# A change to a kernel

A Trainium2 kernel in Tile for eight cores. Each change is traced through the code before it is run; then its result is given, and at the end why.

## The inputs

From the reference program:

~~~python
D_MODEL = 1024
BATCH = 1
SEQ = 1024
DEPTH = 1
D_MIX = D_MODEL
ATTN_HEADS = 8
HEAD_DIM = 64
D_ATTN = ATTN_HEADS * HEAD_DIM
D_CONV = D_MIX - D_ATTN
CONV_GROUPS = 8
CONV_K = 31
DILATED_PATTERNS = ((128, 1), (512, 4), (2048, 16))
BLK = 128
D_FF = 2816
D_IN = 3 * D_ATTN + 2 * D_CONV
EPS = 1e-6
kernel_name = "hybrid_dilated_attn_conformer_conv_macaron"
_drawn_inputs = setup_float32
def setup_float32(seed: int = 0) -> dict:
    key = jax.random.key(0)
    ks = jax.random.split(key, 20)
    L = DEPTH
    def nrm(k, shape, scale):
        return jax.random.normal(k, shape, jnp.float32) * scale
    def gain(k, shape):
        return 1.0 + 0.02 * jax.random.normal(k, shape, jnp.float32)
    return {
        "x": jax.random.normal(ks[0], (BATCH, SEQ, D_MODEL), jnp.float32),
        "ffn1_norm": gain(ks[1], (L, D_MODEL)),
        "ffn1_w_gate": nrm(ks[2], (L, D_MODEL, D_FF), D_MODEL ** -0.5),
        "ffn1_w_up": nrm(ks[3], (L, D_MODEL, D_FF), D_MODEL ** -0.5),
        "ffn1_w_down": nrm(ks[4], (L, D_FF, D_MODEL), D_FF ** -0.5),
        "mix_norm": gain(ks[5], (L, D_MODEL)),
        "w_in": nrm(ks[6], (L, D_MODEL, D_IN), D_MODEL ** -0.5),
        "q_norm": gain(ks[7], (L, HEAD_DIM)),
        "k_norm": gain(ks[8], (L, HEAD_DIM)),
        "conv_w": nrm(ks[9], (L, CONV_K, D_CONV), CONV_K ** -0.5),
        "conv_b": nrm(ks[10], (L, D_CONV), 0.02),
        "conv_ln_g": gain(ks[11], (L, D_CONV)),
        "conv_ln_b": nrm(ks[12], (L, D_CONV), 0.02),
        "w_out": nrm(ks[13], (L, D_MIX, D_MODEL), D_MIX ** -0.5),
        "ffn2_norm": gain(ks[14], (L, D_MODEL)),
        "ffn2_w_gate": nrm(ks[15], (L, D_MODEL, D_FF), D_MODEL ** -0.5),
        "ffn2_w_up": nrm(ks[16], (L, D_MODEL, D_FF), D_MODEL ** -0.5),
        "ffn2_w_down": nrm(ks[17], (L, D_FF, D_MODEL), D_FF ** -0.5),
    }
def setup_float32(seed=0):
    import zlib
    import numpy as np
    out = dict(_drawn_inputs(seed))
    spreads = {}
    factors = {'ffn1_norm': 6.081,
     'mix_norm': 5.854,
     'q_norm': 8.0,
     'k_norm': 8.0,
     'conv_b': 29.312,
     'conv_ln_g': 47.432,
     'conv_ln_b': 56.912,
     'ffn2_norm': 7.826}
    for name, (base, spread) in spreads.items():
        noise = np.random.default_rng([zlib.crc32(name.encode()), seed]).standard_normal(out[name].shape)
        drawn = base * np.exp(spread * noise) if base else spread * noise
        out[name] = __import__('jax').numpy.asarray(drawn.astype(out[name].dtype))
    for name, factor in factors.items():
        out[name] = (out[name] * factor).astype(out[name].dtype)
    return out
def setup_inputs():
    return {k: jnp.asarray(v).astype(jnp.bfloat16) for k, v in setup_float32(0).items()}
~~~

## The kernel

This version passes the check below.

~~~python
import contextlib
import numpy as np
import ml_dtypes
import concourse.bass as bass
from concourse import mybir
from concourse.replica_groups import get_hbm_peer
B16 = mybir.dt.bfloat16
F32 = mybir.dt.float32
I32 = mybir.dt.int32
ALU = mybir.AluOpType
ACT = mybir.ActivationFunctionType
AX = mybir.AxisListType
EPS = 1e-6
D = 1024
FF = 2816
FH = FF // 2
GROUPS = [list(range(8))]
PAIRS = ("core_a", "core_b")
ALL = ("core_a", "core_b", "hbm")
def input_shard_spec():
    return {
        "x": (None, PAIRS, None),
        "ffn1_w_gate": (None, None, "hbm"),
        "ffn1_w_up": (None, None, "hbm"),
        "ffn1_w_down": (None, "hbm", None),
        "ffn2_w_gate": (None, None, "hbm"),
        "ffn2_w_up": (None, None, "hbm"),
        "ffn2_w_down": (None, "hbm", None),
        "conv_w": (None, None, ALL),
        "conv_b": (None, ALL),
    }
def _mask_table():
    t = np.arange(1024)
    off = 7 - t // 128
    inner = t % 128
    p = np.arange(128)[:, None]
    d = 128 * off + p - inner
    c = ((d >= 0) & (d <= 128)).astype(np.int64)
    c += (d >= 0) & (d <= 512) & (d % 4 == 0)
    c += (d >= 0) & (d <= 2048) & (d % 16 == 0)
    return np.array([1e30, 0.0, -np.log(2.0), -np.log(3.0)])[c].astype(np.float32)
def kernel(tc, ins, outs):
    nc = tc.nc
    out = outs[0]
    mask_d = nc.inline_tensor(_mask_table(), name="mask")
    eye_np = np.eye(128, dtype=np.float32).astype(ml_dtypes.bfloat16)
    eye_d = nc.inline_tensor(eye_np, name="eye")
    eye2_np = np.concatenate([np.eye(64), np.eye(64)], 0).astype(ml_dtypes.bfloat16)
    eye2_d = nc.inline_tensor(eye2_np, name="eye2")
    ET = mybir.EngineType
    with contextlib.ExitStack() as st:
        cpool = st.enter_context(tc.sbuf_pool(name="consts", bufs=1))
        wpool = st.enter_context(tc.sbuf_pool(name="weights", bufs=21))
        apool = st.enter_context(tc.sbuf_pool(name="acts", bufs=1))
        tpool = st.enter_context(tc.sbuf_pool(name="temps", bufs=2))
        psum = st.enter_context(tc.psum_pool(name="psum", bufs=2))
        pst = st.enter_context(tc.psum_pool(name="pst", bufs=4))
        def mm_tile(nm):
            return psum.tile([128, 1024], F32, tag="mm", name=nm)
        def h_tile(nm):
            return psum.tile([128, 512], F32, tag="mm", name=nm)
        def f_tile(nm):
            return pst.tile([128, 512], F32, tag="tp", name=nm)
        def tp_tile(nm):
            return pst.tile([128, 1024], B16, tag="tp", name=nm)
        ident = cpool.tile([128, 128], B16, name="ident")
        nc.scalar.dma_start(out=ident[:], in_=eye_d[:, :])
        vec1 = cpool.tile([8, 128], B16, name="vec1")
        nc.scalar.dma_start(out=vec1[:], in_=ins["ffn1_norm"][0, :].rearrange("(k p) -> k p", p=128))
        pid = nc.sync.partition_id()
        par = nc.sync.snap(pid % 2)
        x_par = apool.tile([128, D], B16, tag="s1", name="x_par")
        x_own = apool.tile([128, D], B16, tag="s2", name="x_own")
        xin = ins["x"]
        nc.sync.dma_start(out=x_par[:], in_=xin[0, bass.ds(128 - par * 128, 128), :])
        nc.sync.dma_start(out=x_own[:], in_=xin[0, bass.ds(par * 128, 128), :])
        mhalf = cpool.tile([128, 2], F32, name="mhalf")
        nc.gpsimd.memset(mhalf[:], -0.5)
        ones = cpool.tile([128, 128], F32, name="ones")
        nc.gpsimd.memset(ones[:], 1.0)
        vecs = cpool.tile([18, 128], B16, name="vecs")
        nc.gpsimd.memset(vecs[:], 0.0)
        for i, nm in ((0, "mix_norm"), (8, "ffn2_norm")):
            nc.gpsimd.dma_start(out=vecs[i : i + 8, :], in_=ins[nm][0, :].rearrange("(k p) -> k p", p=128))
        nc.gpsimd.dma_start(out=vecs[16:17, 0:64], in_=ins["q_norm"][:, :])
        nc.gpsimd.dma_start(out=vecs[17:18, 0:64], in_=ins["k_norm"][:, :])
        loads = {}
        def gate(label, inst):
            tc.add_manual_dep(
                loads[label].ins,
                inst.ins.name,
                mybir.DependencyInfo(mybir.DependencyClass.Sync, mybir.DependencyReason.DATA),
                reason="an exchange goes before this load",
            )
        def load_cols(name, c0, c1, ks):
            w, n = c1 - c0, ks.stop - ks.start
            t = wpool.tile([128, 2048], B16, tag="w", name="w")
            v = t[:, 0 : n * w].rearrange("p (k f) -> p k f", k=n)
            src = ins[name][0, :, :].rearrange("(k p) f -> p k f", p=128)
            loads[name, c0, ks.start] = nc.sync.dma_start(out=v, in_=src[:, ks, c0:c1])
            return v
        def load_rows(name, j0, j1):
            n = j1 - j0
            t = wpool.tile([128, 2048], B16, tag="w", name="w")
            v = t[:, 0 : n * D].rearrange("p (j f) -> p j f", j=n)
            src = ins[name][0, :, :].rearrange("(j p) f -> p j f", p=128)
            loads[name, j0] = nc.sync.dma_start(out=v, in_=src[:, j0:j1, :])
            return v
        ALLK, LO, HI = slice(0, 8), slice(0, 4), slice(4, 8)
        with tc.manual_schedule(engines={ET.SP}):
            f1_g, f1_u = [], []
            for a in range(0, FH, 256):
                b = min(a + 256, FH)
                f1_g.append(load_cols("ffn1_w_gate", a, b, ALLK))
                f1_u.append(load_cols("ffn1_w_up", a, b, ALLK))
            f1_d = [load_rows("ffn1_w_down", a, min(a + 2, 11)) for a in range(0, 11, 2)]
            win = {}
            for i, ks in ((3, LO), (4, LO), (3, HI), (4, HI), (0, LO), (0, HI), (1, LO), (1, HI), (2, LO), (2, HI)):
                win[i, ks.start] = load_cols("w_in", 512 * i, 512 * (i + 1), ks)
            mask = cpool.tile([128, 1024], F32, name="mask")
            convb = cpool.tile([128, 64], B16, name="convb")
            nc.sync.dma_start(out=convb[:], in_=ins["conv_b"][0, :].partition_broadcast(128))
            lng = cpool.tile([128, 512], B16, name="lng")
            nc.sync.dma_start(out=lng[:], in_=ins["conv_ln_g"][0, :].partition_broadcast(128))
            lnb = cpool.tile([128, 512], B16, name="lnb")
            nc.sync.dma_start(out=lnb[:], in_=ins["conv_ln_b"][0, :].partition_broadcast(128))
            nc.sync.dma_start(out=mask[:], in_=mask_d[:, :])
            wout = {j: load_rows("w_out", j, j + 2) for j in (4, 6, 0, 2)}
            f2_c = [(0, 512), (512, 1024), (1024, FH)]
            f2_w = {}
            for a, b in f2_c:
                for ks in (LO, HI):
                    for nm in ("gate", "up"):
                        f2_w[nm, a, ks.start] = load_cols("ffn2_w_" + nm, a, b, ks)
            f2_d = [load_rows("ffn2_w_down", a, min(a + 2, 11)) for a in range(0, 11, 2)]
        recv1 = apool.tile([128, D], B16, name="recv1")
        send1 = apool.tile([128, D], B16, tag="s1", name="send1")
        qk_send = apool.tile([128, 8, 128], B16, name="qk_send")
        qk_recv = apool.tile([128, 8, 128], B16, name="qk_recv")
        v_send = apool.tile([128, 8, 66], B16, name="v_send")
        v_recv = apool.tile([128, 8, 66], B16, name="v_recv")
        glu_send = apool.tile([128, 8, 64], B16, name="glu_send")
        glu_recv = apool.tile([128, 8, 64], B16, name="glu_recv")
        y_send = apool.tile([128, 8, 64], B16, name="y_send")
        y_recv = apool.tile([128, 8, 64], B16, name="y_recv")
        o_send = apool.tile([128, 8, 64], B16, name="o_send")
        o_recv = apool.tile([128, 8, 64], B16, name="o_recv")
        h2x = apool.tile([128, D], B16, name="h2x")
        send2 = [apool.tile([128, 512], B16, name=f"send2_{i}") for i in range(2)]
        recv2 = [apool.tile([128, 512], B16, name=f"recv2_{i}") for i in range(2)]
        NG = 4
        GW = D // NG
        g_send = [apool.tile([128, GW], B16, name=f"g_send{i}") for i in range(NG)]
        g_recv = [apool.tile([128, 8, GW], B16, name=f"g_recv{i}") for i in range(NG)]
        G = apool.tile([128, 1056], B16, name="G")
        A2A = "R P S F -> S P R F"
        gain1 = cpool.tile([128, 8], F32, name="gain1")
        gains = cpool.tile([128, 18], F32, name="gains")
        gqk = cpool.tile([64, 1], F32, name="gqk")
        cdiag = cpool.tile([128, 16, 64], B16, name="cdiag")
        dummy = cpool.tile([128, 1], F32, name="dummy")
        def preload(func):
            nc.scalar.activation(dummy[:], mhalf[:, 0:1], func, scale=0.0)
        def evac_dve(dst, tp, g, ks):
            n = ks.stop - ks.start
            nc.vector.tensor_tensor(
                dst[:, ks, :],
                tp[:, ks.start * 128 : ks.stop * 128].rearrange("p (k t) -> p k t", t=128),
                g[:, ks].unsqueeze(2).broadcast_to([128, n, 128]),
                ALU.mult,
            )
        def evac_act(dst, tp, g, ks):
            for k in range(ks.start, ks.stop):
                nc.scalar.activation(dst[:, k, :], tp[:, k * 128 : (k + 1) * 128], ACT.Copy, scale=g[:, k : k + 1])
        def transposes(tp, src, ks):
            for k in range(ks.start, ks.stop):
                cs = slice(k * 128, (k + 1) * 128)
                nc.tensor.transpose(tp[:, cs], src[:, cs], ident[:])
        shared = [recv1, qk_recv, v_recv, glu_recv, y_recv, o_recv, h2x] + recv2 + g_recv
        with tc.collective(
            replica_groups=GROUPS,
            shared_outs=[t[:] for t in shared],
            sems=9 + NG,
        ) as cc, tc.manual_schedule(engines={ET.PE, ET.DVE, ET.Activation}):
            s_pair, s_qk, s_v, s_glu, s_y, s_o, s_h2 = cc.sems[:7]
            s_r2 = cc.sems[7:9]
            s_g = cc.sems[9:]
            def to_peer(dst, src, sem):
                for arm in tc.SwitchCoreId([ET.Pool], n=128):
                    peer = get_hbm_peer(arm.pa)
                    cc.remote_dma(
                        dst,
                        src,
                        remote_sem=sem,
                        pid=peer.peer_pid,
                        routing_id=peer.peer_routing_id,
                        dma_engine_mask=peer.peer_dma_mask,
                    )
                cc.wait_inc(sem, 16, acquire=[dst])
            tpv = tp_tile("tp_vec1")
            nc.tensor.transpose(tpv[:, 0:8], vec1[:], ident[0:8, 0:8])
            preload(ACT.Silu)
            nc.vector.tensor_copy(gain1[:], tpv[:, 0:8])
            xT = apool.tile([128, 8, 256], B16, tag="a4", name="xT")
            ssx = tpool.tile([128, 2], F32, tag="ss2", name="ssx")
            tpx = []
            for xt in (x_par, x_own):
                for ks in (LO, HI):
                    tp = tp_tile("tp_x")
                    transposes(tp, xt[:, ks.start * 128 : ks.stop * 128], LO)
                    tpx.append(tp)
            junk = tpool.tile([128, D], B16, tag="t2", bufs=4, name="junk")
            nc.scalar.activation(junk[:], x_par[:], ACT.Square, accum_out=ssx[:, 0:1])
            evac_dve(xT[:, LO, 0:128], tpx[0], gain1[:, LO], LO)
            evac_dve(xT[:, HI, 0:128], tpx[1], gain1[:, HI], LO)
            evac_act(xT[:, LO, 128:256], tpx[2], gain1[:, LO], LO)
            evac_dve(xT[:, HI, 128:256], tpx[3], gain1[:, HI], LO)
            junk = tpool.tile([128, D], B16, tag="t2", bufs=4, name="junk")
            nc.scalar.activation(junk[:], x_own[:], ACT.Square, accum_out=ssx[:, 1:2])
            vx = tpool.tile([128, 2], F32, tag="vx", name="vx")
            nc.gpsimd.tensor_scalar(vx[:], ssx[:], 1.0 / D, EPS, ALU.mult, ALU.add)
            rx = tpool.tile([128, 2], F32, tag="rx", name="rx")
            nc.gpsimd.tensor_tensor(rx[:], vx[:], mhalf[:], ALU.pow)
            eye2 = cpool.tile([128, 64], B16, name="eye2")
            nc.gpsimd.dma_start(out=eye2[:], in_=eye2_d[:, :])
            cw_raw = cpool.tile([31, 64], B16, name="cw_raw")
            nc.gpsimd.dma_start(out=cw_raw[:], in_=ins["conv_w"][0, :, :])
            nc.gpsimd.memset(v_send[:], 1.0)
            nc.gpsimd.memset(G[:, 0:32], 0.0)
            nc.gpsimd.memset(G[:, 1052:1056], 0.0)
            dr = tpool.tile([128, 256], F32, tag="dr", bufs=1, name="dr")
            R = apool.tile([128, 256], F32, name="R")
            def row_scales():
                for i in range(2):
                    nc.vector.tensor_scalar(dr[:, 128 * i : 128 * i + 128], ident[:], rx[:, i : i + 1], None, ALU.mult)
                ps = h_tile("ps_r")
                nc.tensor.matmul(ps[:, 0:256], ones[:], dr[:], start=True, stop=True)
                nc.vector.tensor_copy(R[:], ps[:, 0:256])
            def tables():
                tpv = tp_tile("tp_vecs")
                nc.tensor.transpose(tpv[:, 0:18], vecs[:], ident[0:18, 0:18])
                nc.vector.tensor_copy(gains[:], tpv[:, 0:18])
                nc.vector.tensor_scalar(gqk[:], gains[0:64, 16:17], gains[0:64, 17:18], -0.125, ALU.mult, ALU.mult)
                tpw = tp_tile("tp_cw")
                nc.tensor.transpose(tpw[0:64, 0:31], cw_raw[:], ident[0:31, 0:31])
                cwp = cpool.tile([128, 16], F32, name="cwp")
                nc.vector.memset(cwp[:], 0.0)
                even = tpw[0:64, 0:32].rearrange("p (i two) -> p i two", two=2)
                nc.vector.tensor_copy(cwp[0:64, :], even[:, :, 0])
                nc.vector.tensor_copy(cwp[64:128, 0:15], even[:, 0:15, 1])
                nc.vector.tensor_tensor(
                    cdiag[:],
                    eye2[:].unsqueeze(1).broadcast_to([128, 16, 64]),
                    cwp[:].unsqueeze(2).broadcast_to([128, 16, 64]),
                    ALU.mult,
                )
            hT = apool.tile([128, 11, 256], B16, tag="hid", name="hT")
            def gate_up(j):
                ps = f_tile("ps_gu")
                v = ps[:].rearrange("p (two t) -> p two t", two=2)
                o = (j % 2) * 128
                for g, wt in ((0, f1_g[j // 2]), (1, f1_u[j // 2])):
                    for k in range(8):
                        nc.tensor.matmul(v[:, g, :], wt[:, k, o : o + 128], xT[:, k, :], start=k == 0, stop=k == 7)
                return v
            def swiglu(j, v):
                gr = tpool.tile([128, 256], F32, tag="gr", name="gr")
                nc.vector.tensor_tensor(gr[:], v[:, 0, :], R[:], ALU.mult)
                sg = tpool.tile([128, 256], B16, tag="sg", name="sg")
                nc.scalar.activation(sg[:], gr[:], ACT.Silu)
                ur = tpool.tile([128, 256], F32, tag="ur", name="ur")
                nc.vector.tensor_tensor(ur[:], v[:, 1, :], R[:], ALU.mult)
                nc.vector.tensor_tensor(hT[:, j, :], sg[:], ur[:], ALU.mult)
            for j in range(11):
                v = gate_up(j)
                if j == 0:
                    row_scales()
                if j == 7:
                    tables()
                swiglu(j, v)
            def down1(ps, i, h, js=range(11)):
                for j in js:
                    nc.tensor.matmul(
                        ps[:],
                        hT[:, j, i * 128 : (i + 1) * 128],
                        f1_d[j // 2][:, j % 2, h * 512 : (h + 1) * 512],
                        start=j == 0,
                        stop=j == 10,
                    )
            psp = [h_tile(f"ps_dp{h}") for h in range(2)]
            down1(psp[0], 0, 0)
            nc.scalar.activation(send1[:, 0:512], psp[0][:], ACT.Copy, scale=0.5)
            down1(psp[1], 0, 1)
            gate(("w_in", 0, 0), nc.vector.tensor_scalar(send1[:, 512:1024], psp[1][:], 0.5, None, ALU.mult))
            to_peer(recv1[:], send1[:], s_pair)
            pso = [h_tile(f"ps_do{h}") for h in range(2)]
            down1(pso[0], 1, 0)
            xr = apool.tile([128, D], F32, tag="a4", name="xr")
            h1 = apool.tile([128, D], B16, name="h1")
            ss2 = tpool.tile([128, 2], F32, tag="ss2", name="ss_h1")
            h1T = apool.tile([128, 8, 128], B16, tag="tt", name="h1T")
            for h in range(2):
                cs = slice(h * 512, (h + 1) * 512)
                nc.vector.tensor_tensor(xr[:, cs], x_own[:, cs], recv1[:, cs], ALU.add)
                if h == 0:
                    down1(pso[1], 1, 1, range(0, 8))
                nc.vector.scalar_tensor_tensor(h1[:, cs], pso[h][:], 0.5, xr[:, cs], ALU.mult, ALU.add)
                tp = tp_tile("tp_h1")
                if h == 0:
                    transposes(tp, h1[:, cs], LO)
                    evac_dve(h1T[:, LO, :], tp, gains[:, LO], LO)
                    down1(pso[1], 1, 1, range(8, 11))
                else:
                    h1_tail = tp
                junk = tpool.tile([128, D], B16, tag="t2", bufs=4, name="junk")
                nc.scalar.activation(junk[:, cs], h1[:, cs], ACT.Square, accum_out=ss2[:, h : h + 1])
            v1 = apool.tile([128, 3], F32, name="v1")
            r1 = apool.tile([128, 2], F32, name="r1")
            nc.gpsimd.tensor_tensor(v1[:, 0:1], ss2[:, 0:1], ss2[:, 1:2], ALU.add)
            nc.gpsimd.tensor_scalar(v1[:, 1:2], v1[:, 0:1], 1.0 / D, EPS, ALU.mult, ALU.add)
            nc.gpsimd.tensor_tensor(r1[:, 0:1], v1[:, 1:2], mhalf[:, 0:1], ALU.pow)
            nc.gpsimd.tensor_scalar(r1[:, 1:2], r1[:, 0:1], 0.5, None, ALU.mult)
            nc.gpsimd.tensor_scalar(v1[:, 2:3], v1[:, 1:2], EPS, None, ALU.mult)
            def win_mm(dst, i, ks=ALLK, c0=0, c1=512):
                for k in range(ks.start, ks.stop):
                    nc.tensor.matmul(
                        dst, h1T[:, k, :], win[i, k // 4 * 4][:, k % 4, c0:c1], start=k == 0, stop=k == 7
                    )
            psca, pscg = f_tile("ps_ca"), f_tile("ps_cg")
            win_mm(psca[:], 3, LO)
            transposes(h1_tail, h1[:, 512:1024], LO)
            evac_dve(h1T[:, HI, :], h1_tail, gains[:, HI], LO)
            win_mm(pscg[:], 4, LO)
            win_mm(psca[:], 3, HI)
            win_mm(pscg[:], 4, HI)
            th = tpool.tile([128, 512], F32, tag="f2", bufs=2, name="th")
            ca = tpool.tile([128, 512], F32, tag="f2", bufs=2, name="ca")
            nc.scalar.activation(ca[:], psca[:], ACT.Copy, scale=r1[:, 1:2])
            nc.scalar.activation(th[:], pscg[:], ACT.Tanh, scale=r1[:, 1:2])
            preload(ACT.Sqrt)
            gate(
                ("w_out", 4),
                nc.vector.scalar_tensor_tensor(
                    glu_send[:],
                    th[:].rearrange("p (h d) -> p h d", d=64),
                    1.0,
                    ca[:].rearrange("p (h d) -> p h d", d=64),
                    ALU.add,
                    ALU.mult,
                ),
            )
            inc = cc.remote_dma_broadcast_einops(glu_recv[:], glu_send[:], remote_sem=s_glu, rearrange=A2A)
            cc.wait_inc(s_glu, inc, acquire=[glu_recv[:]])
            psq, psk0, psk1 = h_tile("ps_q"), h_tile("ps_k0"), f_tile("ps_k1")
            ssq = [apool.tile([128, n], F32, name=f"ssq{i}") for i, n in enumerate((8, 4, 4))]
            parts = [(0, psq[:], 0, 512), (1, psk0[:, 0:256], 0, 256), (1, psk1[:, 0:256], 256, 512)]
            def qk_squares(n):
                i, src, c0, c1 = parts[n]
                win_mm(src, i, ALLK, c0, c1)
                sq = tpool.tile([128, 512], F32, tag="f2", bufs=2, name="sq")
                nc.scalar.activation(sq[:, 0 : c1 - c0], src, ACT.Square)
                nc.vector.reduce_sum(ssq[n][:], sq[:, 0 : c1 - c0].rearrange("p (h d) -> p h d", d=64), AX.X)
            def qk_root(n):
                nc.scalar.activation(ssq[n][:], ssq[n][:], ACT.Sqrt, scale=1.0 / 64, bias=v1[:, 2:3])
                nc.vector.reciprocal(ssq[n][:], ssq[n][:])
            def qk_scale(n):
                i, src, c0, c1 = parts[n]
                return nc.vector.tensor_tensor(
                    qk_send[:, c0 // 64 : c1 // 64, 64 * i : 64 * i + 64],
                    src.rearrange("p (h d) -> p h d", d=64),
                    ssq[n][:].unsqueeze(2).broadcast_to([128, (c1 - c0) // 64, 64]),
                    ALU.mult,
                )
            qk_squares(0)
            qk_squares(1)
            qk_root(0)
            qk_scale(0)
            qk_root(1)
            qk_squares(2)
            qk_scale(1)
            qk_root(2)
            qk_scale(2)
            inc = cc.remote_dma_broadcast_einops(qk_recv[:], qk_send[:], remote_sem=s_qk, rearrange=A2A)
            cc.wait_inc(s_qk, inc, acquire=[qk_recv[:]])
            psv = f_tile("ps_v")
            win_mm(psv[:], 2)
            gate(
                ("w_out", 0),
                nc.scalar.activation(
                    v_send[:, :, 0:64], psv[:].rearrange("p (h d) -> p h d", d=64), ACT.Copy, scale=r1[:, 0:1]
                ),
            )
            preload(ACT.Exp)
            inc = cc.remote_dma_broadcast_einops(v_recv[:], v_send[:], remote_sem=s_v, rearrange=A2A)
            cc.wait_inc(s_v, inc, acquire=[v_recv[:]])
            tpg = tp_tile("tp_g")
            for b in range(8):
                nc.tensor.transpose(tpg[0:64, b * 128 : (b + 1) * 128], glu_recv[:, b, :], ident[:])
            nc.vector.tensor_copy(G[0:64, 30:1054], tpg[0:64, :])
            nc.vector.tensor_copy(G[64:128, 29:1053], G[0:64, 30:1054])
            pc = pst.tile([128, 8, 64], F32, tag="tp", name="ps_conv")
            def conv_blocks(b0, b1):
                for b in range(b0, b1):
                    for i in range(16):
                        nc.tensor.matmul(
                            pc[:, b, :],
                            G[:, 128 * b + 2 * i : 128 * b + 2 * i + 128],
                            cdiag[:, i, :],
                            start=i == 0,
                            stop=i == 15,
                        )
            conv_blocks(0, 2)
            qT = apool.tile([64, 1024], B16, name="qT")
            kT = apool.tile([64, 1024], B16, name="kT")
            tps = []
            for b0, b1 in ((0, 6), (6, 8)):
                tp = tp_tile("tp_qk")
                for b in range(b0, b1):
                    nc.tensor.transpose(tp[:, (b - b0) * 128 : (b - b0 + 1) * 128], qk_recv[:, b, :], ident[:])
                tps.append(tp)
            nc.vector.tensor_copy(kT[:, 0:768], tps[0][64:128, 0:768])
            nc.scalar.activation(qT[:, 768:1024], tps[1][0:64, 0:256], ACT.Copy, scale=gqk[:])
            nc.vector.tensor_copy(kT[:, 768:1024], tps[1][64:128, 0:256])
            nc.scalar.activation(qT[:, 0:768], tps[0][0:64, 0:768], ACT.Copy, scale=gqk[:])
            mn = apool.tile([128, 8], F32, name="mn")
            def scores(qb):
                W = 128 * (qb + 1)
                ps = mm_tile("ps_s")
                for n0 in range(0, W, 512):
                    n1 = min(W, n0 + 512)
                    nc.tensor.matmul(ps[:, n0:n1], qT[:, qb * 128 : (qb + 1) * 128], kT[:, n0:n1], start=True, stop=True)
                m = mn[:, qb : qb + 1]
                sm = tpool.tile([128, D], F32, tag="sm", bufs=3, name="sm")
                nc.vector.tensor_tensor_reduce(
                    sm[:, 0:W], ps[:, 0:W], mask[:, 1024 - W : 1024], 1.0, 3.0e38, ALU.add, ALU.min, m
                )
                p = tpool.tile([128, D], B16, tag="t2", bufs=4, name="p")
                nc.scalar.activation(p[:, 0:W], sm[:, 0:W], ACT.Exp, scale=-1.0, bias=m)
                return p
            po = {}
            def flip(qb, p):
                W = 128 * (qb + 1)
                tp = tp_tile("tp_p")
                transposes(tp, p, slice(0, qb + 1))
                pt = tpool.tile([128, D], B16, tag="pt", bufs=2, name="pt")
                return pt, tp, W
            def evac_p(qb, flipped):
                pt, tp, W = flipped
                if qb % 2:
                    nc.vector.tensor_copy(pt[:, 0:W], tp[:, 0:W])
                else:
                    nc.scalar.activation(pt[:, 0:W], tp[:, 0:W], ACT.Copy)
                return pt
            def values(qb, pt):
                h = qb // 4
                if qb % 4 == 3:
                    po[h] = pst.tile([128, 4, 65], F32, tag="tp", name="ps_o")
                for kb in range(qb + 1):
                    nc.tensor.matmul(
                        po[h][:, qb % 4, :],
                        pt[:, kb * 128 : (kb + 1) * 128],
                        v_recv[:, kb, 0:65],
                        start=kb == 0,
                        stop=kb == qb,
                    )
            def normalise(h):
                rl = tpool.tile([128, 4], F32, tag="rl", name="rl")
                nc.vector.reciprocal(rl[:], po[h][:, :, 64])
                return nc.vector.tensor_tensor(
                    o_send[:, 4 * h : 4 * h + 4, :],
                    po[h][:, :, 0:64],
                    rl[:].unsqueeze(2).broadcast_to([128, 4, 64]),
                    ALU.mult,
                )
            z = tpool.tile([128, 512], F32, tag="f2", bufs=2, name="z")
            def layernorm():
                stats = tpool.tile([128, 6], F32, tag="stats", name="stats")
                mv = tpool.tile([128, 2], F32, tag="mv", name="mv")
                yf = y_recv[:].rearrange("p s f -> p (s f)")
                nc.vector.bn_stats(stats[:], yf)
                nc.vector.bn_aggr(mv[:], stats[:])
                vl = tpool.tile([128, 2], F32, tag="vl", name="vl")
                nc.gpsimd.tensor_scalar(vl[:, 0:1], mv[:, 1:2], EPS, None, ALU.add)
                nc.gpsimd.tensor_tensor(vl[:, 1:2], vl[:, 0:1], mhalf[:, 0:1], ALU.pow)
                nc.vector.scalar_tensor_tensor(z[:], yf, mv[:, 0:1], lng[:], ALU.subtract, ALU.mult)
                return vl
            def affine(vl):
                nc.vector.scalar_tensor_tensor(z[:], z[:], vl[:, 1:2], lnb[:], ALU.mult, ALU.add)
            p, pts = {}, {}
            p[7] = scores(7)
            p[6] = scores(6)
            conv_blocks(2, 4)
            p[5] = scores(5)
            conv_blocks(4, 5)
            p[4] = scores(4)
            for qb in range(7, -1, -1):
                f = flip(qb, p[qb])
                if qb == 7:
                    conv_blocks(5, 6)
                if qb == 6:
                    conv_blocks(6, 8)
                if qb >= 4:
                    p[qb - 4] = scores(qb - 4)
                pts[qb] = evac_p(qb, f)
                if qb == 6:
                    gate(
                        ("ffn2_w_gate", 0, 4),
                        nc.vector.tensor_tensor(
                            y_send[:], pc[:], convb[:].unsqueeze(1).broadcast_to([128, 8, 64]), ALU.add
                        ),
                    )
                    inc = cc.remote_dma_broadcast_einops(y_recv[:], y_send[:], remote_sem=s_y, rearrange=A2A)
                    cc.wait_inc(s_y, inc, acquire=[y_recv[:]])
                if qb < 7:
                    values(qb + 1, pts[qb + 1])
                if qb == 3:
                    normalise(1)
                if qb == 2:
                    ln = layernorm()
                if qb == 1:
                    affine(ln)
            values(0, pts[0])
            gate(("ffn2_w_up", 512, 0), normalise(0))
            inc = cc.remote_dma_broadcast_einops(o_recv[:], o_send[:], remote_sem=s_o, rearrange=A2A)
            cc.wait_inc(s_o, inc, acquire=[o_recv[:]])
            tz = tpool.tile([128, 512], F32, tag="f2", bufs=2, name="tz")
            nc.scalar.activation(tz[:], z[:], ACT.Tanh, scale=0.5)
            zc = tpool.tile([128, 512], B16, tag="zc", bufs=1, name="zc")
            nc.vector.scalar_tensor_tensor(zc[:], tz[:], 1.0, z[:], ALU.add, ALU.mult)
            preload(ACT.Silu)
            cat = apool.tile([128, 8, 128], B16, name="cat")
            tpz = tp_tile("tp_z")
            transposes(tpz, zc, LO)
            nc.vector.tensor_scalar(cat[:, 4:8, :], tpz[:, 0:512].rearrange("p (k t) -> p k t", k=4), 0.5, None, ALU.mult)
            psw = [h_tile(f"ps_w{h}") for h in range(2)]
            def wout_mm(h, ks):
                cs = slice(h * 512, (h + 1) * 512)
                for k in ks:
                    nc.tensor.matmul(psw[h][:], cat[:, k, :], wout[k // 2 * 2][:, k % 2, cs], start=k == 4, stop=k == 3)
            wout_mm(0, (4, 5, 6, 7))
            wout_mm(1, (4, 5, 6, 7))
            of = o_recv[:].rearrange("p s f -> p (s f)")
            for i in range(2):
                tp = tp_tile("tp_o")
                transposes(tp, of[:, 256 * i : 256 * i + 256], slice(0, 2))
                src = tp[:, 0:256].rearrange("p (k t) -> p k t", k=2)
                if i:
                    nc.scalar.activation(cat[:, 2:4, :], src, ACT.Copy)
                else:
                    nc.vector.tensor_copy(cat[:, 0:2, :], src)
            wout_mm(0, (0, 1, 2, 3))
            wout_mm(1, (0, 1, 2, 3))
            h2 = apool.tile([128, D], B16, tag="s2", name="h2")
            ss2 = tpool.tile([128, 2], F32, tag="ss2", name="ss_h2")
            h2T = [apool.tile([128, 8, 128], B16, name=f"h2T{i}") for i in range(2)]
            v2 = apool.tile([128, 4], F32, name="v2")
            r2 = apool.tile([128, 2], F32, name="r2")
            for h in range(2):
                cs = slice(h * 512, (h + 1) * 512)
                add = nc.vector.tensor_tensor(h2[:, cs], psw[h][:], h1[:, cs], ALU.add)
                tp = tp_tile("tp_h2")
                transposes(tp, h2[:, cs], LO)
                ks = (LO, HI)[h]
                if h == 0:
                    evac_act(h2T[1][:, ks, :], tp, gains[:, 8:12], LO)
                else:
                    gate(("ffn2_w_gate", 1024, 0), add)
                    evac_dve(h2T[1][:, ks, :], tp, gains[:, 12:16], LO)
            to_peer(h2x[:], h2[:], s_h2)
            for h in range(2):
                cs = slice(h * 512, (h + 1) * 512)
                junk = tpool.tile([128, D], B16, tag="t2", bufs=4, name="junk")
                nc.scalar.activation(junk[:, cs], h2[:, cs], ACT.Square, accum_out=ss2[:, h : h + 1])
            nc.gpsimd.tensor_tensor(v2[:, 0:1], ss2[:, 0:1], ss2[:, 1:2], ALU.add)
            nc.gpsimd.tensor_scalar(v2[:, 1:2], v2[:, 0:1], 1.0 / D, EPS, ALU.mult, ALU.add)
            nc.gpsimd.tensor_tensor(r2[:, 1:2], v2[:, 1:2], mhalf[:, 0:1], ALU.pow)
            h2h = apool.tile([128, 11, 256], B16, tag="hid", name="h2h")
            def gate_up2(c, i, between=None):
                a, b = f2_c[c]
                ps = mm_tile("ps_f2")
                for ks in (LO, HI):
                    for o, nm in ((0, "gate"), (512, "up")):
                        for k in range(ks.start, ks.stop):
                            nc.tensor.matmul(
                                ps[:, o : o + b - a],
                                h2T[i][:, k, :],
                                f2_w[nm, a, ks.start][:, k % 4, :],
                                start=k == 0,
                                stop=k == 7,
                            )
                        if between and (ks, nm) == (HI, "gate"):
                            between()
                return ps
            def partner_tokens():
                for h in range(2):
                    tp = tp_tile("tp_h2x")
                    transposes(tp, h2x[:, 512 * h : 512 * h + 512], LO)
                    ks = (LO, HI)[h]
                    if h == 0:
                        evac_act(h2T[0][:, ks, :], tp, gains[:, 8:12], LO)
                    else:
                        evac_dve(h2T[0][:, ks, :], tp, gains[:, 12:16], LO)
            def swiglu2(c, i, ps):
                w = f2_c[c][1] - f2_c[c][0]
                sg = tpool.tile([128, 512], B16, tag="sg2", name="sg2")
                nc.scalar.activation(sg[:, 0:w], ps[:, 0:w], ACT.Silu, scale=r2[:, i : i + 1])
                hh = tpool.tile([128, 512], B16, tag="hh", name="hh")
                nc.vector.scalar_tensor_tensor(
                    hh[:, 0:w], ps[:, 512 : 512 + w], r2[:, i : i + 1], sg[:, 0:w], ALU.mult, ALU.mult
                )
                return hh
            def to_hidden(c, i, hh):
                a, b = f2_c[c]
                tph = tp_tile("tp_h")
                transposes(tph, hh, slice(0, (b - a) // 128))
                src = tph[:, 0 : b - a].rearrange("p (k t) -> p k t", t=128)
                dst = h2h[:, a // 128 : b // 128, 128 * i : 128 * i + 128]
                if i:
                    nc.scalar.activation(dst, src, ACT.Copy)
                else:
                    nc.vector.tensor_copy(dst, src)
            prev = None
            for c, i in ((0, 1), (0, 0), (1, 1), (1, 0), (2, 0), (2, 1)):
                ps = gate_up2(c, i, partner_tokens if prev is None else None)
                hh = swiglu2(c, i, ps)
                if prev is None:
                    junk = tpool.tile([128, D], B16, tag="t2", bufs=4, name="junk")
                    nc.scalar.activation(junk[:], h2x[:], ACT.Square, accum_out=v2[:, 2:3])
                    nc.gpsimd.tensor_scalar(v2[:, 3:4], v2[:, 2:3], 1.0 / D, EPS, ALU.mult, ALU.add)
                    nc.gpsimd.tensor_tensor(r2[:, 0:1], v2[:, 3:4], mhalf[:, 0:1], ALU.pow)
                else:
                    to_hidden(*prev)
                prev = (c, i, hh)
            def down2(dst, i, c0, c1, js=range(11)):
                for j in js:
                    nc.tensor.matmul(
                        dst,
                        h2h[:, j, i * 128 : (i + 1) * 128],
                        f2_d[j // 2][:, j % 2, c0:c1],
                        start=j == 0,
                        stop=j == 10,
                    )
            for h in range(2):
                ps = f_tile("ps_p2")
                if h == 0:
                    down2(ps[:], 0, 0, 512, range(0, 8))
                    to_hidden(*prev)
                    down2(ps[:], 0, 0, 512, range(8, 11))
                else:
                    down2(ps[:], 0, 512, 1024)
                nc.scalar.activation(send2[h][:], ps[:], ACT.Copy, scale=0.5)
                to_peer(recv2[h][:], send2[h][:], s_r2[h])
            xr2 = apool.tile([128, D], F32, tag="a4", name="xr2")
            rows = out[0, :, :].rearrange("(r p) f -> p r f", p=128)
            for g in range(NG):
                cs = slice(g * GW, (g + 1) * GW)
                ps = h_tile("ps_out")
                down2(ps[:, 0:GW], 1, g * GW, (g + 1) * GW)
                if g % 2 == 0:
                    h = g // 2
                    hs = slice(h * 512, h * 512 + 512)
                    nc.vector.tensor_tensor(xr2[:, hs], h2[:, hs], recv2[h][:], ALU.add)
                nc.vector.scalar_tensor_tensor(g_send[g][:], ps[:, 0:GW], 0.5, xr2[:, cs], ALU.mult, ALU.add)
                inc = cc.remote_dma_broadcast_einops(
                    g_recv[g][:], g_send[g][:], remote_sem=s_g[g], repeat="R P F -> S P R F"
                )
                cc.wait_inc(s_g[g], inc, acquire=[g_recv[g][:]])
                nc.sync.dma_start(out=rows[:, :, cs], in_=g_recv[g][:])
~~~

## The check

Each version is built for the chip and then run in the instruction-level simulator with its race detector on. The run must end, and the outputs must be finite and agree with the reference within bounds. A version can fail by a data race, a semaphore race, a deadlock, NaN or inf, wrong values, a read of memory that it has not written, or a refusal by the build. The simulator fills memory that was never written with NaN and refuses most reads of bytes that still belong to an earlier tile. Tile gives a tile its slot at its first write; tiles of one tag take their slots in the order in which the code first writes them, while other ready work may be reordered; a deadlock over slots is found when the kernel is built.

## Change 1, to the kernel above

~~~diff
--- before.py
+++ after.py
@@ -3,7 +3,7 @@
 import ml_dtypes
 import concourse.bass as bass
 from concourse import mybir
-from concourse.replica_groups import get_hbm_peer
+from concourse.replica_groups import get_cc_xor_peer_info, get_hbm_peer
 B16 = mybir.dt.bfloat16
 F32 = mybir.dt.float32
 I32 = mybir.dt.int32
@@ -151,7 +151,7 @@
         NG = 4
         GW = D // NG
         g_send = [apool.tile([128, GW], B16, name=f"g_send{i}") for i in range(NG)]
-        g_recv = [apool.tile([128, 8, GW], B16, name=f"g_recv{i}") for i in range(NG)]
+        g_recv = [apool.tile([128, 7, GW], B16, name=f"g_recv{i}") for i in range(NG)]
         G = apool.tile([128, 1056], B16, name="G")
         A2A = "R P S F -> S P R F"
         gain1 = cpool.tile([128, 8], F32, name="gain1")
@@ -197,6 +197,22 @@
                         dma_engine_mask=peer.peer_dma_mask,
                     )
                 cc.wait_inc(sem, 16, acquire=[dst])
+            def to_first(dst, src, sem):
+                for arm in tc.SwitchCoreId([ET.Pool], n=128):
+                    r = arm.logical % 8
+                    if r:
+                        first = get_cc_xor_peer_info(arm.logical, r)
+                        cc.remote_dma(
+                            dst[:, r - 1, :],
+                            src[:],
+                            remote_sem=sem,
+                            pid=first.peer_pid,
+                            routing_id=first.peer_routing_id,
+                            dma_engine_mask=first.peer_dma_mask,
+                        )
+                    else:
+                        masks = [get_cc_xor_peer_info(arm.logical + i, i).peer_dma_mask for i in range(1, 8)]
+                        cc.wait_inc(sem, sum(m.bit_count() for m in masks), acquire=[dst[:]])
             tpv = tp_tile("tp_vec1")
             nc.tensor.transpose(tpv[:, 0:8], vec1[:], ident[0:8, 0:8])
             preload(ACT.Silu)
@@ -299,9 +315,9 @@
             h1 = apool.tile([128, D], B16, name="h1")
             ss2 = tpool.tile([128, 2], F32, tag="ss2", name="ss_h1")
             h1T = apool.tile([128, 8, 128], B16, tag="tt", name="h1T")
+            nc.vector.tensor_tensor(xr[:], x_own[:], recv1[:], ALU.add)
             for h in range(2):
                 cs = slice(h * 512, (h + 1) * 512)
-                nc.vector.tensor_tensor(xr[:, cs], x_own[:, cs], recv1[:, cs], ALU.add)
                 if h == 0:
                     down1(pso[1], 1, 1, range(0, 8))
                 nc.vector.scalar_tensor_tensor(h1[:, cs], pso[h][:], 0.5, xr[:, cs], ALU.mult, ALU.add)
@@ -409,7 +425,7 @@
                             start=i == 0,
                             stop=i == 15,
                         )
-            conv_blocks(0, 2)
+            conv_blocks(0, 1)
             qT = apool.tile([64, 1024], B16, name="qT")
             kT = apool.tile([64, 1024], B16, name="kT")
             tps = []
@@ -418,6 +434,7 @@
                 for b in range(b0, b1):
                     nc.tensor.transpose(tp[:, (b - b0) * 128 : (b - b0 + 1) * 128], qk_recv[:, b, :], ident[:])
                 tps.append(tp)
+            conv_blocks(1, 2)
             nc.vector.tensor_copy(kT[:, 0:768], tps[0][64:128, 0:768])
             nc.scalar.activation(qT[:, 768:1024], tps[1][0:64, 0:256], ACT.Copy, scale=gqk[:])
             nc.vector.tensor_copy(kT[:, 768:1024], tps[1][64:128, 0:256])
@@ -429,6 +446,9 @@
                 for n0 in range(0, W, 512):
                     n1 = min(W, n0 + 512)
                     nc.tensor.matmul(ps[:, n0:n1], qT[:, qb * 128 : (qb + 1) * 128], kT[:, n0:n1], start=True, stop=True)
+                return ps
+            def weights(qb, ps):
+                W = 128 * (qb + 1)
                 m = mn[:, qb : qb + 1]
                 sm = tpool.tile([128, D], F32, tag="sm", bufs=3, name="sm")
                 nc.vector.tensor_tensor_reduce(
@@ -487,21 +507,23 @@
             def affine(vl):
                 nc.vector.scalar_tensor_tensor(z[:], z[:], vl[:, 1:2], lnb[:], ALU.mult, ALU.add)
             p, pts = {}, {}
-            p[7] = scores(7)
-            p[6] = scores(6)
+            p[7] = weights(7, scores(7))
+            p[6] = weights(6, scores(6))
             conv_blocks(2, 4)
-            p[5] = scores(5)
+            p[5] = weights(5, scores(5))
             conv_blocks(4, 5)
-            p[4] = scores(4)
+            p[4] = weights(4, scores(4))
             for qb in range(7, -1, -1):
                 f = flip(qb, p[qb])
+                if qb >= 4:
+                    sc = scores(qb - 4)
                 if qb == 7:
                     conv_blocks(5, 6)
                 if qb == 6:
                     conv_blocks(6, 8)
+                pts[qb] = evac_p(qb, f)
                 if qb >= 4:
-                    p[qb - 4] = scores(qb - 4)
-                pts[qb] = evac_p(qb, f)
+                    p[qb - 4] = weights(qb - 4, sc)
                 if qb == 6:
                     gate(
                         ("ffn2_w_gate", 0, 4),
@@ -514,19 +536,19 @@
                 if qb < 7:
                     values(qb + 1, pts[qb + 1])
                 if qb == 3:
+                    ln = layernorm()
                     normalise(1)
                 if qb == 2:
-                    ln = layernorm()
+                    affine(ln)
+                    tz = tpool.tile([128, 512], F32, tag="f2", bufs=2, name="tz")
+                    nc.scalar.activation(tz[:], z[:], ACT.Tanh, scale=0.5)
                 if qb == 1:
-                    affine(ln)
+                    zc = tpool.tile([128, 512], B16, tag="zc", bufs=1, name="zc")
+                    nc.vector.scalar_tensor_tensor(zc[:], tz[:], 1.0, z[:], ALU.add, ALU.mult)
             values(0, pts[0])
             gate(("ffn2_w_up", 512, 0), normalise(0))
             inc = cc.remote_dma_broadcast_einops(o_recv[:], o_send[:], remote_sem=s_o, rearrange=A2A)
             cc.wait_inc(s_o, inc, acquire=[o_recv[:]])
-            tz = tpool.tile([128, 512], F32, tag="f2", bufs=2, name="tz")
-            nc.scalar.activation(tz[:], z[:], ACT.Tanh, scale=0.5)
-            zc = tpool.tile([128, 512], B16, tag="zc", bufs=1, name="zc")
-            nc.vector.scalar_tensor_tensor(zc[:], tz[:], 1.0, z[:], ALU.add, ALU.mult)
             preload(ACT.Silu)
             cat = apool.tile([128, 8, 128], B16, name="cat")
             tpz = tp_tile("tp_z")
@@ -661,8 +683,6 @@
                     hs = slice(h * 512, h * 512 + 512)
                     nc.vector.tensor_tensor(xr2[:, hs], h2[:, hs], recv2[h][:], ALU.add)
                 nc.vector.scalar_tensor_tensor(g_send[g][:], ps[:, 0:GW], 0.5, xr2[:, cs], ALU.mult, ALU.add)
-                inc = cc.remote_dma_broadcast_einops(
-                    g_recv[g][:], g_send[g][:], remote_sem=s_g[g], repeat="R P F -> S P R F"
-                )
-                cc.wait_inc(s_g[g], inc, acquire=[g_recv[g][:]])
-                nc.sync.dma_start(out=rows[:, :, cs], in_=g_recv[g][:])
+                to_first(g_recv[g], g_send[g], s_g[g])
+                nc.sync.dma_start(out=rows[:, 0, cs], in_=g_send[g][:])
+                nc.sync.dma_start(out=rows[:, 1:8, cs], in_=g_recv[g][:])
~~~

### Trace

**Step 1. The hunks in order.**
- Import: adds `get_cc_xor_peer_info`.
- `g_recv`: four tiles shrink from `[128, 8, 256]` to `[128, 7, 256]` bf16, all still in `shared`.
- `to_first`: new helper with Pool arms, one remote write per core with `r` non-zero, and one wait where `r` is 0. It uses `s_g`.
- `xr`: two half adds become one full add before the loop (tag `a4`, reads `recv1`).
- Convolution: block 1 moves behind the `tp_qk` transposes (bank `pc`).
- `scores` is split into matmuls (tag `mm`) and `weights` (tags `sm`, `t2`). In the loop, `scores` moves earlier and `weights` moves behind `evac_p`.
- `layernorm` moves to trip 3, `affine` and `tz` to trip 2, `zc` to trip 1 (tags `f2`, `zc`).
- Final exchange: `to_first` plus two output DMAs replaces the broadcast.

**Step 2. Full-width `xr`.** Does any reader now run before its bytes exist? The add covers columns 0 to 1023 of `xr` from `x_own` and `recv1`, behind `cc.wait_inc(sem, 16, acquire=[dst])`. Slot `a4` previously held `xT`, whose last readers are the `gate_up` matmuls, before any `down1` on PE. The vector queue stands at this add while PE runs `down1(pso[1], 1, 1, range(0, 8))`, which needs only `hT`, `f1_d` and a `mm` slot. The two `mm` slots before `pso` held `psp[0]` and `psp[1]`, both drained into `send1` earlier. The peer's send depends on nothing after its own add. No cycle forms.

**Step 3. Convolution split.** `pc` is `8*64*4 = 2048` bytes, one bank. Block 0 runs 16 matmuls, `start` at `i == 0` and `stop` at `i == 15`, and closes. Eight transposes then write the two `tp_qk` tiles, which are other slots. Block 1 opens with `start`, which by the Trainium skill's PSUM page clears bits over the bank but not data, so block 0's sums stand. First writes in tag `tp` keep the order `tpg`, `pc`, `tp_qk`, `tp_qk`. The first vector read of `pc` is the `y_send` add in trip 6, after `conv_blocks(6, 8)`.

**Step 4. Scores and weights.** Tag `mm` has two slots. Could `scores(3)` stand before the release of its slot?
- Before the loop the order is `weights(7)`, `weights(6)`, `weights(5)`, `weights(4)`. Tiles 7 and 5 share a slot in turn, as do 6 and 4.
- Trip 7: PE does `flip(7)`, `scores(3)`, conv 5. Score tile 3 needs the release of tile 5, which is the reduce inside `weights(5)`, already ahead of `evac_p(7)` on the vector queue. Then come `evac_p(7)` (vector) and `weights(3)`. Probability tile 3 takes the `t2` slot of `p[7]`, whose last reader is `flip(7)`.
- Trip 6: PE does `flip(6)`, `scores(2)`, conv 6 and 7, `values(7)`. ScalarE copies `pts[6]` and then runs the exponential of 2. The vector queue does `weights(2)`, then `y_send`, which waits for conv 7. PE gets there, because `scores(2)` needs only the finished `weights(4)`.
- Trip 4: `scores(0)` needs tile 2, released in trip 6. `p[0]` takes the slot of `p[4]`, which `flip(4)` has read.
- Trips 3 to 0 have no scores and `sc` is not read.

Tag `sm` with three slots follows the exponentials, each issued after its reduce. Names hold: `weights` recomputes `W`, and `qb - 4` matches `sc`.

**Step 5. Layernorm one trip earlier.** In trip 3 the vector queue stops for `y_recv` before `normalise(1)`. Can a core then wait for one that waits for it? Every core's `y_send` is in trip 6, ahead of its own `layernorm`, and the broadcast does not need trip 3. `values(4)` precedes `normalise(1)` on PE, so `po[1]` is complete. `ps_o` for `h = 0` is first written in trip 2, while bank `po[1]` is released by `normalise(1)` in trip 3, which stands on the vector queue behind the stop for `y_recv`.

`ln` is set in trip 3 and read in trip 2. `affine` needs `vl[:, 1:2]` from Pool, computed from `mv`. In tag `f2`, `z` is written in trip 3 and `tz` in trip 2. The two slots last held `sq` tiles, finished by `reduce_sum` long before, and both stay live until `zc`. The `Tanh` runs after the last `Exp`; the Trainium skill's ScalarE page puts both in `exp_and_others`. `zc` in trip 1 reads `tz` and `z`, and its only reader, `transposes(tpz, zc, LO)`, comes later. `lng` and `lnb` are loaded before the gated `w_out` loads, so SP has no cycle.

**Step 6. Indices of `to_first`.** With logical 0, `r = 0`: the arm sends nothing. With logical 1, `r = 1`: exclusive-or with 1 gives 0, slot 0. With logical 5: 5 xor 5 is 0, slot 4. With logical 7: 7 xor 7 is 0, slot 6. Slots 0 to 6 are disjoint, each `[128, 256]` against `src[:]` of `[128, 256]`. Output row 0 comes from core 0's `g_send`, rows 1 to 7 from slots 0 to 6, so slot `r - 1` is token block `r`, the former broadcast order. No index leaves its tile.

**Step 7. Counts.** Core 0 waits on `sum(m.bit_count() for m in masks)`, the masks for `logical + i` xor `i` with `i` from 1 to 7, the same calls that the senders make. If each write posts one increment per engine in its mask, the total is exact and cannot be met before all seven land. That is in line with 16 for the pair. How `remote_dma` counts increments is in no printed line. Each `s_g[g]` serves one exchange, so increments of two chunks cannot mix. The wait's `acquire` covers the whole tile, and the SP load follows it. The wait sits inside arms; how the builder joins arms is unseen too.

**Step 8. The other seven cores.** On core 3, who writes `g_recv[g]` before `nc.sync.dma_start(out=rows[:, 1:8, cs], in_=g_recv[g][:])`? Nobody: every remote write targets core 0, and the arm with `r = 3` has no wait. The bytes are never-written SBUF, NaN in the simulator, copied into core 3's rows 1 to 7, and its row 0 holds token block 3. So cores 1 to 7 give an unusable `out`. No engine computes on these bytes, and `g_recv` has its own slots, so no earlier tile's bytes are met. Whether `out` is taken from every core or only the first is not in the printed lines. `to_first`, with row 0 filled from the local `g_send`, is consistent only with a result read on the first core.

**Step 9. Weighing.** Everything up to the last exchange closes on queue order and slot order. Core 0's output is complete and in order. The riskiest new access is the read of `g_recv` on the SP queue: on core 0 it is closed by `cc.wait_inc(sem, sum(...), acquire=[dst[:]])`; on cores 1 to 7 nothing closes it. If every core's output were examined, NaN there would be the first failure, or else a refused unwritten read. The consistent design for one reading core makes a pass somewhat the more likely forecast, with NaN as the runner-up.

Verdict before the run: it passes the check (chance of passing: 62 in 100).

### Result

The version read memory that it had not written, or went out of bounds.

~~~text
concourse.bass_interp.WorkerFailure: Worker process crashed during simulation: 2 (exit code 1), 4 (exit code 1), 5 (exit code 1), 6 (exit code 1)
Worker 2 raised RuntimeError: Attempt to read data for sbuf tensor g_recv0_264 (id: 88) accessed memory that's uninitialized
(The other workers' errors are in this exception's `raised`, and on stderr.)
~~~

## Trying a fix

Step 8 found this fault. The tensor `g_recv0_264` is `g_recv[0]`, and workers 2, 4, 5 and 6 are among the seven cores that nobody writes. The repair tried here keeps the output stores on the core that collects; filling the bytes would store meaningless rows on the other seven.

~~~diff
--- before.py
+++ after.py
@@ -685,4 +685,6 @@
                 nc.vector.scalar_tensor_tensor(g_send[g][:], ps[:, 0:GW], 0.5, xr2[:, cs], ALU.mult, ALU.add)
                 to_first(g_recv[g], g_send[g], s_g[g])
-                nc.sync.dma_start(out=rows[:, 0, cs], in_=g_send[g][:])
-                nc.sync.dma_start(out=rows[:, 1:8, cs], in_=g_recv[g][:])
+                for arm in tc.SwitchCoreId([ET.SP], n=128):
+                    if arm.logical % 8 == 0:
+                        nc.sync.dma_start(out=rows[:, 0, cs], in_=g_send[g][:])
+                        nc.sync.dma_start(out=rows[:, 1:8, cs], in_=g_recv[g][:])
~~~

Only the core with remainder 0 now reads `g_recv`, behind the announced count, so all four chunks lose the unwritten read. The SP switch stands after the Pool join and is new: its engine list or its many empty arms could be refused. Seven cores leave `out` unwritten, which fails if their outputs are examined. The remote counts are also tested for the first time. A pass is somewhat more likely. Chance of passing: 66 in 100.

The patched version passed the check.

The pass confirms that the unwritten read is gone, that the stores build inside an SP switch and that core 0's counts suffice; the patched version was not run on a chip. The patch cures the fault. It gives up both stores on seven cores, so their `out` stays unwritten, and the pass shows that this is accepted. The `g_send` store read written bytes everywhere; no run shows that moving it was needed.

## Why change 1 failed

The stated check fails a read of unwritten memory by itself, whether or not its output is compared. The load stood outside the arms of `to_first`; the join pads the other arms' counts up to the largest, so it neither hung nor was protected. Before the change the `repeat=` broadcast pushed into `g_recv` on all eight cores.

Checker only: on a chip the copy would move whatever bytes lay there into outputs that are not compared (not run).

The trace in hindsight. Step 8 found the place but discounted it with "No engine computes on these bytes" and turned to whether `out` is taken from every core. That assumed an unwritten read matters only through a compared output. A DMA source is a read too, so the seven cores fail whichever output is compared. Step 8 also has NaN copied into the output rows; the message shows that the simulator refuses such a read instead.

Step 9 repeats the error: "If every core's output were examined" makes a certain failure conditional. The forecast should have been a failure by the unwritten read, not a pass with NaN as the runner-up. The guess that only the first core's result matters fits the pass of the patched version, but it could not excuse the load.

Step 7 left open how the arms join; the padding of their counts settles that.

To carry over. When an exchange is narrowed to fewer receivers, check every later read of the receive buffer on the cores that no longer receive. A plain DMA of never-written bytes fails this check even where its output is ignored.
